# A change to a kernel

A Trainium2 kernel in raw Bass. Each change is traced through the code before it is run; then its result is given, and at the end why.

## The inputs

From the reference program:

~~~python
D_MODEL = 1024
BATCH = 1
SEQ = 256
DEPTH = 2
D_MIX = D_MODEL
CONV_CH = D_MIX // 4
CONV_WIDTH = 31
MLA_HEADS = 6
MLA_NOPE = 64
MLA_ROPE = 32
MLA_V = 64
MLA_Q_RANK = 256
MLA_KV_RANK = 128
DIFF_HEADS = 6
DIFF_HD = 32
DIFF_V = 2 * DIFF_HD
IN_COLS = 2 * CONV_CH + MLA_Q_RANK + MLA_KV_RANK + MLA_ROPE + 3 * DIFF_HEADS * DIFF_V
D_FF = 2816
N_EXPERTS = 8
TOP_K = 2
N_DENSE = (DEPTH + 1) // 2
N_MOE = DEPTH // 2
Q_BLOCK = 128
ROPE_THETA = 10000.0
RMS_EPS = 1e-6
LN_EPS = 1e-5
kernel_name = 'hybrid_conv_mla_diffattn_moe'
_drawn_inputs = setup_inputs
def setup_inputs(seed: int = 0) -> dict:
    key = jax.random.key(seed)
    ks = list(jax.random.split(key, 32))
    def nrm(shape, scale):
        return scale * jax.random.normal(ks.pop(), shape, jnp.float32)
    def gain(shape):
        return 1.0 + nrm(shape, 0.02)
    D, C, L = D_MODEL, CONV_CH, DEPTH
    return {
        'x': nrm((BATCH, SEQ, D), 1.0),
        'attn_norm': gain((L, D)),
        'w_in': nrm((L, D, IN_COLS), D ** -0.5),
        'b_glu': nrm((L, 2 * C), 0.02),
        'w_dw': nrm((L, CONV_WIDTH, C), CONV_WIDTH ** -0.5),
        'b_dw': nrm((L, C), 0.02),
        'conv_ln_g': gain((L, C)),
        'conv_ln_b': nrm((L, C), 0.02),
        'w_pw': nrm((L, C, C), C ** -0.5),
        'b_pw': nrm((L, C), 0.02),
        'q_norm': gain((L, MLA_Q_RANK)),
        'w_uq': nrm((L, MLA_Q_RANK, MLA_HEADS * (MLA_NOPE + MLA_ROPE)), MLA_Q_RANK ** -0.5),
        'kv_norm': gain((L, MLA_KV_RANK)),
        'w_ukv': nrm((L, MLA_KV_RANK, MLA_HEADS * (MLA_NOPE + MLA_V)), MLA_KV_RANK ** -0.5),
        'lambda_q1': nrm((L, DIFF_HD), 0.1),
        'lambda_k1': nrm((L, DIFF_HD), 0.1),
        'lambda_q2': nrm((L, DIFF_HD), 0.1),
        'lambda_k2': nrm((L, DIFF_HD), 0.1),
        'diff_subln': gain((L, DIFF_V)),
        'w_out': nrm((L, D_MIX, D), D_MIX ** -0.5),
        'ffn_norm': gain((L, D)),
        'w_gate_dense': nrm((N_DENSE, D, D_FF), D ** -0.5),
        'w_up_dense': nrm((N_DENSE, D, D_FF), D ** -0.5),
        'w_down_dense': nrm((N_DENSE, D_FF, D), D_FF ** -0.5),
        'w_router': nrm((N_MOE, D, N_EXPERTS), D ** -0.5),
        'w_gate_exp': nrm((N_MOE, N_EXPERTS, D, D_FF), D ** -0.5),
        'w_up_exp': nrm((N_MOE, N_EXPERTS, D, D_FF), D ** -0.5),
        'w_down_exp': nrm((N_MOE, N_EXPERTS, D_FF, D), D_FF ** -0.5),
        'final_norm': gain((D,)),
    }
def setup_inputs(seed=0):
    import zlib
    import numpy as np
    out = dict(_drawn_inputs(seed))
    spreads = {}
    factors = {'b_glu': 3.384,
     'conv_ln_g': 3.262,
     'conv_ln_b': 9.226,
     'q_norm': 8.0,
     'kv_norm': 7.732,
     'final_norm': 26.765,
     'b_pw': 6.217,
     'diff_subln': 4.838,
     'ffn_norm': 3.218}
    for name, (base, spread) in spreads.items():
        noise = np.random.default_rng([zlib.crc32(name.encode()), seed]).standard_normal(out[name].shape)
        drawn = base * np.exp(spread * noise) if base else spread * noise
        out[name] = __import__('jax').numpy.asarray(drawn.astype(out[name].dtype))
    for name, factor in factors.items():
        out[name] = (out[name] * factor).astype(out[name].dtype)
    return out
~~~

## The kernel

This version passes the check below. Parts that the changes do not touch are left out, as marked.

~~~python
import math
from contextlib import ExitStack
import numpy as np
import concourse.bass as bass
from concourse import mybir
ALU = mybir.AluOpType
ACT = mybir.ActivationFunctionType
AX = mybir.AxisListType
F32 = mybir.dt.float32
F32R = mybir.dt.float32r
I32 = mybir.dt.int32
U32 = mybir.dt.uint32
P = 128
D = 1024
T = 256
TT = T // P
KT = D // P
# ... lines 18 to 22 left out
HEADS = 6
# ... lines 24 to 27 left out
NE = 8
# ... lines 29 to 40 left out
FC = 256
NCH = FF // FC
NFF = 3 * NCH
PIECE = 2048
RAW_A, RAW_M, SPLIT = 4, 11, 3
NA = 2 * (NIN + NOUT) + NFF
ITEMS_MAX = NE + 3
LAYER_PIECE0 = [0, NIN + NOUT + NFF]
# ... lines 49 to 58 left out
CA = 5
CS_U = 5
CS_TAPS = CS_U - 1 + TAPS * 2
# ... lines 62 to 68 stand in the diff
SETUP_V = 5 + 2 * LAYERS + HEADS
def ff_order():
    order = [("G", 0), ("U", 0)]
    for c in range(1, NCH):
        order += [("G", c), ("U", c), ("D", c - 1)]
# ... lines 74 to 77 left out
K_ID = 0
K_U = K_ID + P
K_IOTA = K_U + P
# ... lines 81 to 109 left out
def build(nc, a, out):
    with ExitStack() as ctx:
        region = [ctx]
        def sb(name, shape, dt=F32):
            return region[0].enter_context(nc.sbuf_tensor(name, shape, dt))
        def sem(name):
            return ctx.enter_context(nc.semaphore(name))
        bank = [ctx.enter_context(nc.psum_tensor(f"bank{i}", [P, 512], F32)) for i in range(8)]
# ... lines 118 to 121 left out
        xn = sb("xn", [P, TT, D])
        hT_hi = sb("hT_hi", [P, KT, T], F32R)
        hT_lo = sb("hT_lo", [P, KT, T], F32R)
# ... lines 125 to 129 left out
        ms = sb("ms", [P, TT])
        rstd = sb("rstd", [P, TT])
        half_neg = sb("half_neg", [P, 2 * HEADS])
# ... lines 133 to 140 stand in the diff
        w_uq = sb("w_uq", [P, 2, HEADS * QD])
        w_ukv = sb("w_ukv", [P, HEADS * KVD])
        tabs = sb("tabs", [P, K_END2])
# ... lines 144 to 192 left out
        mixers.close()
        region[0] = ctx
        raw_m = sb("raw_m", [P, RAW_M - RAW_A, PIECE])
# ... lines 196 to 201 stand in the diff
        idf = sb("idf", [P, TT, NE])
        gap = sb("gap", [P, TT])
        e2 = sb("e2", [P, TT])
        w_top = sb("w_top", [P, 3, TT])
        oh = sb("oh", [P, 2, TT, NE])
        gw = sb("gw", [P, 2, TT, NE])
        chosen = sb("chosen", [P, TT, NE])
        less1 = sb("less1", [P, TT, NE])
        pos = sb("pos", [P, TT, NE])
        pos_m = sb("pos_m", [P, TT, NE])
        pos_hi = sb("pos_hi", [P, TT, NE])
        cnt = sb("cnt", [P, NE])
# ... lines 214 to 219 left out
        it_i = sb("it_i", [P, 4], I32)
        pos_item = sb("pos_item", [P, TT, ITEMS_MAX + 1])
        g_item = sb("g_item", [P, TT, ITEMS_MAX + 1])
        p_col = sb("p_col", [P, TT])
        g_col = sb("g_col", [P, TT])
        onehot = sb("onehot", [P, TT, P], F32R)
        onehot_t = sb("onehot_t", [P, TT, P], F32R)
# ... lines 227 to 230 left out
        sel_hi = hT_hi[:, 0:4, :].rearrange("p a b -> p (a b)").rearrange("p (k s) -> p k s", k=KT)
        sel_lo = hT_lo[:, 0:4, :].rearrange("p a b -> p (a b)").rearrange("p (k s) -> p k s", k=KT)
        y_hi = hT_hi[:, 4:8, :].rearrange("p a b -> p (a b)")
        y_lo = hT_lo[:, 4:8, :].rearrange("p a b -> p (a b)")
        ident = consts[:, K_ID:K_ID + P]
        upper = consts[:, K_U:K_U + P]
        iota = consts[:, K_IOTA:K_IOTA + P]
# ... lines 238 to 247 left out
        gfin_in = sem("gfin_in")
# ... lines 249 to 254 left out
        setup_v = sem("setup_v")
        setup_a = sem("setup_a")
# ... lines 257 to 260 left out
        hT_mm = sem("hT_mm")
        hThi_done = sem("hThi_done")
        hTlo_done = sem("hTlo_done")
# ... lines 264 to 285 left out
        x_upd = sem("x_upd")
# ... lines 287 to 291 left out
        route_mm = sem("route_mm")
        route_v = sem("route_v")
        route_a = sem("route_a")
# ... lines 295 to 309 stand in the diff
        trunk_uses = [len(range(s, NA, RAW_A)) if s < RAW_A else 0 for s in range(RAW_M)]
        def expert_slot(i, j):
            s = j % RAW_M
            tile = raw_a[:, s, :] if s < RAW_A else raw_m[:, s - RAW_A, :]
            return tile, raw_in[s], 16 * (trunk_uses[s] + j // RAW_M + 1) + i * (16 * NFF // RAW_M)
        def in_piece_view(t, p):
            c = IN_PIECES[p][1]
            return t[:, 0:KT * c].rearrange("p (k n) -> p k n", k=KT)
        def ff_src(wg, wu, wd, kind, c):
            if kind == "D":
                return wd[c * FC:(c + 1) * FC, :].rearrange("(k p) n -> p k n", p=P)
            w = wg if kind == "G" else wu
# ... lines 322 to 343 left out
        def _(sp):
# ... lines 345 to 379 left out
            def expert_loads(e, i, first):
                for j, (kind, c) in enumerate(ORDER):
# ... lines 382 to 389 left out
                    if kind == "D":
                        src = a["w_down_exp"][0][one, c * FC:(c + 1) * FC, :].rearrange("e (k p) n -> p (e k) n", p=P)
                    else:
                        w = a["w_gate_exp" if kind == "G" else "w_up_exp"][0]
                        src = w[one, :, c * FC:(c + 1) * FC].rearrange("e (k p) n -> p (e k) n", p=P)
# ... lines 395 to 399 left out
            n_items = sp.value_load(it_i[0:1, 0:1], min_val=NE, max_val=ITEMS_MAX)
# ... lines 401 to 406 left out
        def _(pool):
# ... lines 408 to 416 left out
            pool.dma_start(wr[:], a["w_router"][0].rearrange("(k p) e -> p k e", p=P)).then_inc(params_in, 16)
# ... lines 418 to 427 left out
            for l in range(LAYERS):
                norm_pow(2 * l)
                if l > 0:
                    pool.wait_ge(x_upd, 8)
                    nc.gpsimd.memset(u_pad[:], 0.0).then_inc(const_set, 1)
                pool.wait_ge(od_step, OD_STEPS * l + 5)
                nc.gpsimd.tensor_tensor(o_rstd[:].rearrange("p h t -> p (h t)"), o_ms[:].rearrange("p h t -> p (h t)"),
                                        half_neg[:], ALU.pow).then_inc(od_pow, 1)
                if l == LAYERS - 1:
# ... lines 437 to 442 stand in the diff
            norm_pow(2 * LAYERS)
        def hi_of(n):
            return hi_ring[:, n % SPLIT, :]
# ... lines 446 to 448 left out
        def _(act):
            A = nc.scalar.activation
            def split(n):
# ... lines 452 to 456 left out
                A(hi_of(n)[:, 0:w], t[:, 0:w], ACT.Copy).then_inc(hi_ready, 1)
            def split_expert(i, j):
                t, s, v = expert_slot(i, j)
                act.wait_ge(s, v)
                act.wait_ge(piece_used, NA + j - SPLIT + 1 + i * NFF)
                A(hi_of(NA + j), t, ACT.Copy).then_inc(hi_ready, 1)
            def norm_squares(j, upd=None):
                for t in range(TT):
                    if upd is None:
                        act.wait_ge(x_in[t], 16)
                    else:
                        act.wait_ge(x_upd, upd + 2 * t + 2)
                    A(xn[:, t, :], x[:, t, :], ACT.Square, accum_out=ss[:, t:t + 1]).then_inc(sumsq, 1)
            def norm_evac(j, g0):
                for k in range(KT):
                    if k % 2 == 0:
                        act.wait_ge(hT_mm, 4 * j + k // 2 + 1)
                    A(hT_hi[:, k, :], bank[k // 2][:, (k % 2) * T:(k % 2 + 1) * T], ACT.Copy,
# ... lines 475 to 480 left out
            A(vecs[:], bank[4][:, 0:V_END], ACT.Copy).then_inc(setup_a, 1)
            act.wait_ge(setup_a, 1)
            for l in range(LAYERS):
# ... lines 484 to 489 left out
                norm_evac(2 * l, V_ATTN + KT * l)
                split(n0 + 2)
                if l == 0:
                    act.wait_ge(setup_t, 2)
# ... lines 494 to 500 stand in the diff
                    ins.then_inc(mid_act, 1)
                for p in range(NIN):
# ... lines 503 to 509 left out
                    elif p == 1:
                        if l == 0:
                            act.wait_ge(setup_v, 1)
# ... lines 513 to 516 left out
                    elif p == 2:
                        A(cq[:], b[:].rearrange("p (c t) -> p c t", c=2), ACT.Copy)
# ... lines 519 to 597 left out
                for m, r3 in enumerate((2, 1, 0)):
                    act.wait_ge(yT_mm, 3 * l + m + 1)
                    A(hT_hi[:, 2 + 2 * r3:4 + 2 * r3, :], bank[r3][:].rearrange("p (c t) -> p c t", c=2),
                      ACT.Copy).then_inc(cat_hi, 1)
# ... lines 602 to 604 left out
                if l == 0:
# ... lines 606 to 609 left out
                    for j, (kind, c) in enumerate(ORDER):
                        if j + 2 < NFF:
                            split(f0 + j + 2)
                        if kind == "U":
                            act.wait_ge(piece_used, dense_done("U", c))
# ... lines 615 to 618 left out
                            for f in range(2):
                                act.wait_ge(prod_done, 2 * c + f + 1)
                                if c >= 2:
                                    act.wait_ge(piece_used, dense_done("D", c - 2))
# ... lines 623 to 654 stand in the diff
                    tc = transposed_after(kind, c)
                    if tc is not None:
                        act.wait_ge(act_t, tc + 1 + i * NCH)
                        if tc >= 2:
                            act.wait_ge(piece_used, expert_done(i, "D", tc - 2))
                        A(m_hi[:, tc % 2, :, :], bank[2 + tc % 2][:, 0:2 * P].rearrange("p (f s) -> p f s", f=2),
                          ACT.Copy).then_inc(act_hi, 1)
                gather_evac(i + 1)
# ... lines 663 to 668 stand in the diff
            act.dma_start(out.rearrange("b (t p) d -> p (b t) d", p=P)[:, 0, :], xn[:, 0, :]).then_inc(out_sent, 16)
            act.dma_start(out.rearrange("b (t p) d -> p (b t) d", p=P)[:, 1, :], xn[:, 1, :]).then_inc(out_sent, 16)
        @block.vector
        def _(dve):
            V = nc.vector
            def split(n):
                w = trunk_width.get(n, PIECE)
                dve.wait_ge(hi_ready, n + 1)
                V.tensor_tensor(lo_of(n)[:, 0:w], raw_slot(n)[0][:, 0:w], hi_of(n)[:, 0:w].bitcast(F32),
                                ALU.subtract).then_inc(lo_ready, 1)
            def split_expert(i, j):
                dve.wait_ge(hi_ready, NA + j + 1 + i * NFF)
                V.tensor_tensor(lo_of(NA + j), expert_slot(i, j)[0], hi_of(NA + j).bitcast(F32),
                                ALU.subtract).then_inc(lo_ready, 1)
            def norm_ms(j):
                for t in range(TT):
                    dve.wait_ge(sumsq, TT * j + t + 1)
                    V.tensor_scalar(ms[:, t:t + 1], ss[:, t:t + 1], 1.0 / D, RMS_EPS, ALU.mult, ALU.add
                                    ).then_inc(ms_ready, 1)
            def norm_rows(j):
                for t in range(TT):
                    dve.wait_ge(rstd_ready, TT * j + t + 1)
                    V.tensor_scalar(xn[:, t, :], x[:, t, :], rstd[:, t:t + 1], None, ALU.mult).then_inc(xn_ready, 1)
            def norm_evac(j, g0):
                for k in range(KT):
                    dve.wait_ge(hThi_done, KT * j + 2 * (k // 2) + 2)
                    V.scalar_tensor_tensor(hT_lo[:, k, :], bank[k // 2][:, (k % 2) * T:(k % 2 + 1) * T],
                                           vecs[:, g0 + k:g0 + k + 1], hT_hi[:, k, :].bitcast(F32),
                                           ALU.mult, ALU.subtract).then_inc(hTlo_done, 1)
            def add_to_x(done, a, banks):
                for q in range(4):
# ... lines 700 to 704 left out
                    V.tensor_tensor(x[:, t, n * 512:(n + 1) * 512], x[:, t, n * 512:(n + 1) * 512], banks[q][:],
                                    ALU.add).then_inc(x_upd, 1)
# ... lines 707 to 709 left out
            dve.wait_ge(setup_a, 1)
            V.tensor_scalar(neg_vecs[:], vecs[:], -1.0, None, ALU.mult).then_inc(setup_v, 1)
            for l in range(LAYERS):
# ... lines 713 to 719 left out
                norm_evac(2 * l, V_ATTN + KT * l)
                split(n0 + 2)
                def setup():
                    dve.wait_ge(params_in, 16 * N_PARAMS)
                    V.tensor_tensor(lam_prod[:], lam_in[:, 0:4:2], lam_in[:, 1:4:2], ALU.mult).then_inc(setup_v, 1)
                    dve.wait_ge(setup_v, 2)
                    V.tensor_reduce(lam_dot[:], lam_prod[:], AX.X, ALU.add).then_inc(setup_v, 1)
                    for h in range(HEADS):
# ... lines 728 to 734 stand in the diff
                def setup_lambda():
                    dve.wait_ge(setup_a, 4)
                    V.tensor_tensor(neg_lam[:], lam_exp[:, 1], lam_exp[:, 0], ALU.subtract).then_inc(setup_v, 1)
                    dve.wait_ge(setup_v, SETUP_V - LAYERS)
                    for m in range(LAYERS):
                        li = 0.8 - 0.6 * math.exp(-0.3 * m)
                        V.tensor_scalar(neg_lam[:, m:m + 1], neg_lam[:, m:m + 1], -li, None, ALU.add).then_inc(setup_v, 1)
# ... lines 742 to 818 left out
                def normalise(g):
# ... lines 820 to 829 left out
                    src = bank[5 + g % 2][:, 0:P * un].rearrange("p (u t d) -> p u t d", u=un, t=2)
# ... lines 831 to 837 left out
                    else:
                        h0 = u0 - 2 * HEADS
# ... lines 840 to 899 left out
                for m, r3 in enumerate((2, 1, 0)):
# ... lines 901 to 903 left out
                    V.tensor_tensor(hT_lo[:, 2 + 2 * r3:4 + 2 * r3, :], bank[r3][:].rearrange("p (c t) -> p c t", c=2),
                                    hT_hi[:, 2 + 2 * r3:4 + 2 * r3, :].bitcast(F32), ALU.subtract).then_inc(cat_lo, 1)
# ... lines 906 to 908 left out
                if l == 0:
# ... lines 910 to 913 left out
                    for j, (kind, c) in enumerate(ORDER):
                        if j + 2 < NFF:
                            split(f0 + j + 2)
                        if kind == "U":
                            for f in range(2):
# ... lines 919 to 921 left out
                                V.tensor_tensor(d_prod[:, c % 2, f, :], bank[(c % 2) * 2 + f][:, T:2 * T],
                                                d_sg[:, c % 2, f, :], ALU.mult).then_inc(prod_done, 1)
                            for f in range(2):
                                dve.wait_ge(act_hi, 2 * c + f + 1)
                                V.tensor_tensor(d_lo[:, c % 2, f, :], d_prod[:, c % 2, f, :],
                                                d_hi[:, c % 2, f, :].bitcast(F32), ALU.subtract).then_inc(act_lo, 1)
# ... lines 928 to 937 stand in the diff
                ins.then_inc(route_v, 1)
# ... lines 939 to 945 stand in the diff
            assert rv[0] == RV_GAP
            for t in range(TT):
                step(V.max_index(idx[:, t, :], m8[:, t, :], lg[:, t, :]), wait=t == TT - 1)
            step(V.tensor_copy(idf[:], idx[:]))
            for t in range(TT):
                for m in range(2):
                    step(V.tensor_scalar(oh[:, m, t, :], iota[:, 0:NE], idf[:, t, m:m + 1], None, ALU.is_equal),
                         wait=False)
# ... lines 954 to 959 stand in the diff
            step(V.tensor_tensor(w_top[:, 1, :], e2[:], w_top[:, 0, :], ALU.mult))
            for t in range(TT):
# ... lines 962 to 980 stand in the diff
                     wait=False)
            step(V.tensor_scalar(it_f[:, 0:1], incl[:, NE - 1:NE], float(NE), None, ALU.add))
            m = 0
            for j in range(3):
                for t in range(TT):
                    for src, dst in ((pos_hi, pos_item), (g_item, g_item)):
                        step(V.tensor_tensor_reduce(junk[:, m, :], sel[:, j, :], src[:, t, 0:NE], 1.0, 0.0, ALU.mult,
                                                    ALU.add, dst[:, t, NE + j:NE + j + 1]), wait=False)
                        m += 1
                step(V.tensor_tensor_reduce(junk[:, m, :], sel[:, j, :], iota[:, 0:NE], 1.0, 0.0, ALU.mult, ALU.add,
                                            it_f[:, 1 + j:2 + j]), wait=False)
# ... lines 992 to 1023 stand in the diff
                        if c >= 2:
# ... lines 1025 to 1030 stand in the diff
                        V.tensor_tensor(m_lo[:, tc % 2, :, :], bank[2 + tc % 2][:, 0:2 * P].rearrange("p (f s) -> p f s", f=2),
                                        m_hi[:, tc % 2, :, :].bitcast(F32), ALU.subtract).then_inc(act_lo, 1)
                    if kind == "U" and c == 5:
                        dve.wait_ge(onehot_tmm, i + 1)
                        dve.wait_ge(x_upd, XU0 + 4 * i)
                        V.tensor_copy(g_col[:], g_item[:, :, bass.ds(i, 1)].rearrange("p t o -> p (t o)")
                                      ).then_inc(route_v, 1)
# ... lines 1038 to 1056 stand in the diff
                dve.wait_ge(rstd_ready, 4 * TT + t + 1)
                V.scalar_tensor_tensor(xn[:, t, :], x[:, t, :], rstd[:, t:t + 1], g_bc[:], ALU.mult, ALU.mult
                                       ).then_inc(xn_ready, 1)
        @block.tensor
        def _(pe):
            M = nc.tensor.matmul
            def mm3(o, lh, ll, rh, rl, start, stop):
                M(o, lh, rh, start=start, stop=False)
                M(o, lh, rl, start=False, stop=False)
                return M(o, ll, rh, start=False, stop=stop)
            def norm_transposes(j):
                for t in range(TT):
                    pe.wait_ge(xn_ready, TT * j + t + 1)
                    for b in range(4):
                        for kk in range(2):
                            k = 2 * b + kk
                            r = nc.tensor.transpose(bank[b][:, kk * T + t * P:kk * T + (t + 1) * P],
                                                    xn[:, t, k * P:(k + 1) * P], ident)
                        if t == TT - 1:
                            r.then_inc(hT_mm, 1)
            pe.wait_ge(early_in, 16 * N_EARLY)
            pe.wait_ge(const_set, 5)
            for l in range(LAYERS):
                n0 = LAYER_PIECE0[l]
                norm_transposes(2 * l)
                if l == 0:
                    nc.tensor.transpose(bank[4][:, 0:V_END], vec_rows[:], ident[0:V_END, 0:V_END]).then_inc(setup_t, 1)
# ... lines 1084 to 1095 left out
                def project(p):
# ... lines 1097 to 1112 left out
                    else:
                        for t in range(TT):
                            for k in range(KT):
                                tok = slice(t * P, (t + 1) * P)
# ... lines 1117 to 1246 left out
                if l == 0:
                    f0 = n0 + NIN + NOUT
                    for j, (kind, c) in enumerate(ORDER):
# ... lines 1250 to 1252 left out
                        if kind == "D":
# ... lines 1254 to 1257 left out
                            for f, q in order:
                                t, nn = q // 2, q % 2
                                tok = slice(t * P, (t + 1) * P)
                                r = mm3(bank[4 + q][:], d_hi[:, c % 2, f, tok], d_lo[:, c % 2, f, tok],
# ... lines 1262 to 1266 left out
                        else:
                            if kind == "G" and c >= 2:
                                pe.wait_ge(prod_done, 2 * (c - 1))
                            for f in range(2):
                                o = bank[(c % 2) * 2 + f][:, 0:T] if kind == "G" else bank[(c % 2) * 2 + f][:, T:2 * T]
                                for k in range(KT):
                                    if j == 0 and f == 0:
                                        pe.wait_ge(hTlo_done, KT + max(k + 1, 2))
# ... lines 1275 to 1288 stand in the diff
            M(bank[5][:, NE:2 * NE], ones[:], chosen[:, 0, :], start=True, stop=False)
# ... lines 1290 to 1298 stand in the diff
                            for t in range(TT):
# ... lines 1300 to 1305 stand in the diff
                for f in range(2):
# ... lines 1307 to 1317 stand in the diff
                    if kind == "D":
                        if c == NCH - 1:
                            transpose_act(i, c)
                            pe.wait_ge(onehot_tdone, i + 1)
                            gather(i + 1)
                        pe.wait_ge(act_lo, GU0 + c + 1 + i * NCH)
                        for f in range(2):
                            for n in range(2):
                                r = mm3(bank[4 + n][:], m_hi[:, c % 2, f, :], m_lo[:, c % 2, f, :],
# ... lines 1327 to 1359 stand in the diff
def kernel(**inputs):
    import concourse.bacc as bacc
    from concourse.bass_utils import run_bass_kernel_spmd as run
# ... lines 1363 to 1365 left out
    a = {name: nc.dram_tensor(f"in_{name}", v.shape, F32, kind="ExternalInput").ap() for name, v in arrays.items()}
    out = nc.dram_tensor("out", (1, T, D), F32, kind="ExternalOutput").ap()
    build(nc, a, out)
    r = run(nc, [{f"in_{name}": v for name, v in arrays.items()}], core_ids=[0])
    return r.results[0]["out"]
~~~

## The check

Each version is built for the chip and then run in the instruction-level simulator with its race detector on. The run must end, and the outputs must be finite and agree with the reference within bounds. A version can fail by a data race, a semaphore race, a deadlock, NaN or inf, wrong values, a read of memory that it has not written, or a refusal by the build. The simulator fills memory that was never written with NaN and refuses most reads of bytes that still belong to an earlier tile.

## Change 1, to the kernel above

~~~diff
--- before.py
+++ after.py
@@ -62,7 +62,7 @@
 CS_CENTRED = CS_TAPS + 1
 CS_NORMED = CS_CENTRED + 1
 CS = CS_NORMED + 3
-RV_GAP, RV_CHOSEN = 4, 12
+RV_GAP, RV_CHOSEN = 5, 13
 GU0 = 2 * NCH
 XU0 = 12
 CR = 8
@@ -133,8 +133,7 @@
         eps_rms = sb("eps_rms", [P, 1])
         eps_ln = sb("eps_ln", [P, 1])
         wr = sb("wr", [P, KT, NE])
-        wr_hi = sb("wr_hi", [P, KT, NE], F32R)
-        wr_lo = sb("wr_lo", [P, KT, NE], F32R)
+        wr_parts = sb("wr_parts", [P, KT, 2, NE], F32R)
         mixers = ExitStack()
         region[0] = mixers
         w_pw = sb("w_pw", [P, 2, CONV])
@@ -196,6 +195,7 @@
         ht_hi = sb("ht_hi", [P, TT, D], F32R)
         ht_lo = sb("ht_lo", [P, TT, D], F32R)
         g_bc = sb("g_bc", [P, D])
+        lg_t = sb("lg_t", [2 * NE, T])
         lg = sb("lg", [P, TT, NE])
         m8 = sb("m8", [P, TT, NE])
         idx = sb("idx", [P, TT, NE], U32)
@@ -295,15 +295,17 @@
         items_ready = sem("items_ready")
         onehot_done = sem("onehot_done")
         gather_mm = sem("gather_mm")
-        gather_hi = sem("gather_hi")
-        gather_lo = sem("gather_lo")
+        gathered = sem("gathered")
         onehot_tmm = sem("onehot_tmm")
         onehot_tdone = sem("onehot_tdone")
         yhi_done = sem("yhi_done")
         ylo_done = sem("ylo_done")
         scat_mm = sem("scat_mm")
+        logits_mm = sem("logits_mm")
+        logits_out = sem("logits_out")
         h_rows = sem("h_rows")
         ht_split = sem("ht_split")
+        ht_lo_done = sem("ht_lo_done")
         block = ctx.enter_context(nc.Block())
         def raw_slot(n):
             return raw_a[:, n % RAW_A, :], raw_in[n % RAW_A], 16 * (n // RAW_A + 1)
@@ -437,6 +439,10 @@
                     pool.wait_ge(x_upd, 12)
                     pool.dma_start(g_bc[:], a["ffn_norm"][l:l + 1, :].broadcast_to([P, D])).then_inc(gfin_in, 16)
                 norm_pow(2 * l + 1)
+            pool.wait_ge(gfin_in, 16)
+            pool.wait_ge(hT_mm, 16)
+            for t in range(TT):
+                nc.gpsimd.tensor_tensor(xn[:, t, :], xn[:, t, :], g_bc[:], ALU.mult).then_inc(h_rows, 1)
             pool.wait_ge(h_rows, 2)
             pool.dma_start(g_bc[:], a["final_norm"].rearrange("(o d) -> o d", o=1).broadcast_to([P, D])
                            ).then_inc(gfin_in, 16)
@@ -494,7 +500,7 @@
                     A(dw[:], bank[7][:, 0:2 * LAYERS * TAPS].rearrange("p (c w) -> p c w", c=2),
                       ACT.Copy).then_inc(setup_a, 1)
                     act.wait_ge(params_in, 16 * N_PARAMS)
-                    A(wr_hi[:], wr[:], ACT.Copy).then_inc(setup_a, 1)
+                    A(wr_parts[:, :, 0, :], wr[:], ACT.Copy).then_inc(setup_a, 1)
                 def mid(g):
                     act.wait_ge(mid_mm, MID * l + g + 1)
                 def mid_inc(ins):
@@ -623,32 +629,33 @@
                                 A(d_hi[:, c % 2, f, :], d_prod[:, c % 2, f, :], ACT.Copy).then_inc(act_hi, 1)
                 else:
                     norm_evac(3, V_FFN + KT)
-            act.wait_ge(h_rows, 2)
-            A(ht_hi[:], xn[:], ACT.Copy).then_inc(ht_split, 1)
+            split_expert(0, 0)
+            act.wait_ge(logits_mm, 1)
+            A(lg_t[:], bank[4][0:2 * NE, 0:T], ACT.Copy).then_inc(logits_out, 1)
+            for t in range(TT):
+                act.wait_ge(h_rows, t + 1)
+                A(ht_hi[:, t, :], xn[:, t, :], ACT.Copy).then_inc(ht_split, 1)
             act.wait_ge(route_v, RV_GAP)
             A(e2[:], gap[:], ACT.Exp).then_inc(route_a, 1)
-            split_expert(0, 0)
             split_expert(0, 1)
             def gather_evac(i):
-                for h in range(2):
+                for h in range(4):
                     act.wait_ge(gather_mm, 4 * i + h + 1)
-                    A(sel_hi[:, 4 * h:4 * h + 4, :], bank[6 + h][:].rearrange("p (k s) -> p k s", k=4),
-                      ACT.Copy).then_inc(gather_hi, 1)
-            gather_evac(0)
-            act.wait_ge(items_ready, 1)
-            n_items = act.value_load(it_i[0:1, 0:1], min_val=NE, max_val=ITEMS_MAX)
-            with act.Fori(0, n_items) as i:
+                    part, b = (sel_hi, bank[6 + h]) if h < 2 else (sel_lo, bank[h - 2])
+                    h0 = 4 * (h % 2)
+                    A(part[:, h0:h0 + 4, :], b[:].rearrange("p (k s) -> p k s", k=4), ACT.Copy).then_inc(gathered, 1)
+            def item(i, more):
                 for j, (kind, c) in enumerate(ORDER):
-                    if j + 2 < NFF:
+                    if j + 2 < NFF or more is True:
                         split_expert(i, j + 2)
                     else:
-                        with act.If(i < n_items - 1):
+                        with act.If(more):
                             split_expert(i, j + 2)
                     if kind == "U":
                         act.wait_ge(piece_used, expert_done(i, "U", c))
                         act.wait_ge(prod_done, GU0 + c - 1 + i * NCH)
                         A(m_sg[:, c % 2, :], bank[c % 2][:, 0:FC], ACT.Silu).then_inc(sg_done, 1)
-                    if kind == "U" and c == 1:
+                    if kind == "G" and c == 2:
                         act.wait_ge(onehot_tmm, i + 1)
                         A(onehot_t[:], bank[6][:, 0:TT * P].rearrange("p (t s) -> p t s", t=TT),
                           ACT.Copy).then_inc(onehot_tdone, 1)
@@ -663,6 +670,12 @@
                 act.wait_ge(piece_used, expert_done(i, "D", NCH - 1))
                 for h in range(2):
                     A(y_hi[:, h * 512:(h + 1) * 512], bank[4 + h][:], ACT.Copy).then_inc(yhi_done, 1)
+            gather_evac(0)
+            item(0, True)
+            act.wait_ge(items_ready, 1)
+            n_items = act.value_load(it_i[0:1, 0:1], min_val=NE, max_val=ITEMS_MAX)
+            with act.Fori(1, n_items) as i:
+                item(i, i < n_items - 1)
             act.wait_ge(x_upd, XU0 + n_items * 4)
             norm_squares(4)
             act.wait_ge(xn_ready, 5 * TT)
@@ -728,7 +741,7 @@
                         slope = 2.0 ** (-8.0 * (h + 1) / HEADS)
                         V.scalar_tensor_tensor(bias[:, h, :], dist, -slope, mask, ALU.mult, ALU.add).then_inc(setup_v, 1)
                     dve.wait_ge(setup_a, 3)
-                    V.tensor_tensor(wr_lo[:], wr[:], wr_hi[:].bitcast(F32), ALU.subtract).then_inc(setup_v, 1)
+                    V.tensor_tensor(wr_parts[:, :, 1, :], wr[:], wr_parts[:, :, 0, :].bitcast(F32), ALU.subtract).then_inc(setup_v, 1)
                     for m in range(LAYERS):
                         li = 0.8 - 0.6 * math.exp(-0.3 * m)
                         V.tensor_scalar(subln[:, m], subln[:, m], 1.0 - li, None, ALU.mult).then_inc(setup_v, 1)
@@ -928,10 +941,11 @@
                     add_to_x(dense_done("D", NCH - 1), 1, bank[4:8])
                 else:
                     norm_evac(3, V_FFN + KT)
-            dve.wait_ge(gfin_in, 16)
-            dve.wait_ge(hT_mm, 16)
-            for t in range(TT):
-                V.tensor_tensor(xn[:, t, :], xn[:, t, :], g_bc[:], ALU.mult).then_inc(h_rows, 1)
+            def split_rows(t):
+                dve.wait_ge(ht_split, t + 1)
+                V.tensor_tensor(ht_lo[:, t, :], xn[:, t, :], ht_hi[:, t, :].bitcast(F32), ALU.subtract
+                                ).then_inc(ht_lo_done, 1)
+            split_expert(0, 0)
             rv = [0]
             def step(ins, wait=True):
                 rv[0] += 1
@@ -939,7 +953,9 @@
                 if wait:
                     dve.wait_ge(route_v, rv[0])
             dve.wait_ge(route_mm, 1)
-            step(V.tensor_copy(lg[:], bank[4][:, 0:TT * NE].rearrange("p (t e) -> p t e", t=TT)))
+            parts = bank[4][:, T:T + TT * 2 * NE].rearrange("p (t m e) -> p t m e", t=TT, m=2)
+            step(V.tensor_copy(lg[:], parts[:, :, 1]))
+            step(V.tensor_tensor(lg[:], lg[:], parts[:, :, 0], ALU.add))
             for t in range(TT):
                 step(V.max(m8[:, t, :], lg[:, t, :]), wait=t == TT - 1)
             step(V.tensor_tensor(gap[:], m8[:, :, 1], m8[:, :, 0], ALU.subtract), wait=False)
@@ -954,6 +970,24 @@
             dve.wait_ge(route_v, rv[0])
             step(V.tensor_tensor(chosen[:], oh[:, 0], oh[:, 1], ALU.add), wait=False)
             assert rv[0] == RV_CHOSEN
+            step(V.tensor_scalar(less1[:], chosen[:], -1.0, None, ALU.add), wait=False)
+            step(V.memset(pos_item[:], -1.0), wait=False)
+            step(V.memset(g_item[:], 0.0))
+            dve.wait_ge(route_mm, 2)
+            step(V.tensor_tensor(pos[:], bank[5][:, 0:TT * NE].rearrange("p (t e) -> p t e", t=TT), chosen[:],
+                                 ALU.mult))
+            step(V.tensor_tensor(pos_item[:, :, 0:NE], pos[:], less1[:], ALU.add))
+            def make_onehot(i):
+                V.tensor_copy(p_col[:], pos_item[:, :, bass.ds(i, 1)].rearrange("p t o -> p (t o)")
+                              ).then_inc(onehot_done, 1)
+                dve.wait_ge(onehot_done, 1 + i * 3)
+                for t in range(TT):
+                    V.tensor_scalar(onehot[:, t, :], iota, p_col[:, t:t + 1], None, ALU.is_equal
+                                    ).then_inc(onehot_done, 1)
+            make_onehot(0)
+            for t in range(TT):
+                split_rows(t)
+            split_expert(0, 1)
             dve.wait_ge(route_a, 1)
             step(V.tensor_scalar(w_top[:, 2, :], e2[:], 1.0, None, ALU.add))
             step(V.reciprocal(w_top[:, 0, :], w_top[:, 2, :]))
@@ -962,19 +996,11 @@
                 for m in range(2):
                     step(V.tensor_scalar(gw[:, m, t, :], oh[:, m, t, :], w_top[:, m, t:t + 1], None, ALU.mult),
                          wait=False)
-            step(V.tensor_scalar(less1[:], chosen[:], -1.0, None, ALU.add), wait=False)
-            step(V.memset(pos_item[:], -1.0), wait=False)
-            step(V.memset(g_item[:], 0.0))
+            step(V.tensor_copy(cnt[:], bank[5][:, TT * NE:3 * NE]))
             step(V.tensor_tensor(g_item[:, :, 0:NE], gw[:, 0], gw[:, 1], ALU.add), wait=False)
-            dve.wait_ge(route_mm, 2)
-            step(V.tensor_copy(pos[:], bank[5][:, 0:TT * NE].rearrange("p (t e) -> p t e", t=TT)), wait=False)
-            step(V.tensor_copy(cnt[:], bank[5][:, TT * NE:3 * NE]))
-            step(V.tensor_tensor(pos[:], pos[:], chosen[:], ALU.mult), wait=False)
             step(V.tensor_scalar(over[:], cnt[:], float(P), None, ALU.is_gt))
-            step(V.tensor_tensor(pos_m[:], pos[:], less1[:], ALU.add), wait=False)
             step(V.tensor_tensor_scan(incl[:], ones[:, 0:NE], over[:], 0.0, ALU.mult, ALU.add))
-            step(V.tensor_copy(pos_item[:, :, 0:NE], pos_m[:]), wait=False)
-            step(V.tensor_scalar(pos_hi[:], pos_m[:], -float(P), None, ALU.add), wait=False)
+            step(V.tensor_scalar(pos_hi[:], pos_item[:, :, 0:NE], -float(P), None, ALU.add), wait=False)
             step(V.tensor_tensor(rank[:], incl[:], over[:], ALU.subtract))
             for j in range(3):
                 step(V.scalar_tensor_tensor(sel[:, j, :], rank[:], float(j), over[:], ALU.is_equal, ALU.mult),
@@ -992,32 +1018,19 @@
                 m += 1
             dve.wait_ge(route_v, rv[0])
             V.tensor_copy(it_i[:], it_f[:]).then_inc(items_ready, 1)
-            def make_onehot(i):
-                V.tensor_copy(p_col[:], pos_item[:, :, bass.ds(i, 1)].rearrange("p t o -> p (t o)")
-                              ).then_inc(onehot_done, 1)
-                dve.wait_ge(onehot_done, 1 + i * 3)
-                for t in range(TT):
-                    V.tensor_scalar(onehot[:, t, :], iota, p_col[:, t:t + 1], None, ALU.is_equal
-                                    ).then_inc(onehot_done, 1)
-            def gather_evac(i):
-                for h in range(2):
-                    dve.wait_ge(gather_mm, 4 * i + 3 + h)
-                    V.tensor_copy(sel_lo[:, 4 * h:4 * h + 4, :], bank[h][:].rearrange("p (k s) -> p k s", k=4)
-                                  ).then_inc(gather_lo, 1)
-            make_onehot(0)
-            dve.wait_ge(ht_split, 1)
-            V.tensor_tensor(ht_lo[:], xn[:], ht_hi[:].bitcast(F32), ALU.subtract).then_inc(ht_split, 1)
-            split_expert(0, 0)
-            split_expert(0, 1)
-            gather_evac(0)
-            dve.wait_ge(items_ready, 1)
-            n_items = dve.value_load(it_i[0:1, 0:1], min_val=NE, max_val=ITEMS_MAX)
-            with dve.Fori(0, n_items) as i:
+            def scatter_add(i, q):
+                t, n = q // 2, q % 2
+                dve.wait_ge(scat_mm, 4 * i + q + 1)
+                dve.wait_ge(x_upd, XU0 - 3 + q + 4 * i)
+                xs = x[:, t, n * 512:(n + 1) * 512]
+                V.scalar_tensor_tensor(xs, bank[6 + q % 2][:], g_col[:, t:t + 1], xs, ALU.mult, ALU.add
+                                       ).then_inc(x_upd, 1)
+            def item(i, more, first=False):
                 for j, (kind, c) in enumerate(ORDER):
-                    if j + 2 < NFF:
+                    if j + 2 < NFF or more is True:
                         split_expert(i, j + 2)
                     else:
-                        with dve.If(i < n_items - 1):
+                        with dve.If(more):
                             split_expert(i, j + 2)
                     if kind == "U":
                         dve.wait_ge(sg_done, GU0 + c + 1 + i * NCH)
@@ -1025,6 +1038,9 @@
                             dve.wait_ge(act_t, c - 1 + i * NCH)
                         V.tensor_tensor(m_prod[:, c % 2, :], bank[c % 2][:, FC:2 * FC], m_sg[:, c % 2, :],
                                         ALU.mult).then_inc(prod_done, 1)
+                    if not first and c <= 1 and kind == ("U", "G")[c]:
+                        scatter_add(i - 1, 2 * c)
+                        scatter_add(i - 1, 2 * c + 1)
                     tc = transposed_after(kind, c)
                     if tc is not None:
                         dve.wait_ge(act_hi, GU0 + tc + 1 + i * NCH)
@@ -1038,19 +1054,17 @@
                         dve.wait_ge(gather_mm, 4 + 4 * i)
                         dve.wait_ge(onehot_done, 3 + 3 * i)
                         make_onehot(i + 1)
-                gather_evac(i + 1)
+                        dve.wait_ge(route_v, rv[0] + 1 + i)
                 for h in range(2):
                     dve.wait_ge(yhi_done, 2 * i + 1 + h)
                     V.tensor_tensor(y_lo[:, h * 512:(h + 1) * 512], bank[4 + h][:],
                                     y_hi[:, h * 512:(h + 1) * 512].bitcast(F32), ALU.subtract).then_inc(ylo_done, 1)
-                dve.wait_ge(route_v, rv[0] + 1 + i)
-                for q in range(4):
-                    t, n = q // 2, q % 2
-                    dve.wait_ge(scat_mm, 4 * i + q + 1)
-                    dve.wait_ge(x_upd, XU0 - 3 + q + 4 * i)
-                    xs = x[:, t, n * 512:(n + 1) * 512]
-                    V.scalar_tensor_tensor(xs, bank[6 + q % 2][:], g_col[:, t:t + 1], xs, ALU.mult, ALU.add
-                                           ).then_inc(x_upd, 1)
+            item(0, True, first=True)
+            n_items = dve.value_load(it_i[0:1, 0:1], min_val=NE, max_val=ITEMS_MAX)
+            with dve.Fori(1, n_items) as i:
+                item(i, i < n_items - 1)
+            for q in range(4):
+                scatter_add(n_items - 1, q)
             norm_ms(4)
             dve.wait_ge(gfin_in, 32)
             for t in range(TT):
@@ -1275,14 +1289,17 @@
                                     r = mm3(o, wh[:, k, f * P:(f + 1) * P], wl[:, k, f * P:(f + 1) * P],
                                             hT_hi[:, k, :], hT_lo[:, k, :], k == 0, k == KT - 1)
                             r.then_inc(piece_used, 1)
-            pe.wait_ge(hTlo_done, 4 * KT)
             pe.wait_ge(setup_v, SETUP_V)
+            for k in range(KT):
+                pe.wait_ge(hTlo_done, 3 * KT + k + 1)
+                w = wr_parts[:, k].rearrange("p m e -> p (m e)")
+                M(bank[4][0:2 * NE, 0:T], w, hT_hi[:, k, :], start=k == 0, stop=False)
+                r = M(bank[4][0:2 * NE, 0:T], w, hT_lo[:, k, :], start=False, stop=k == KT - 1)
+            r.then_inc(logits_mm, 1)
+            pe.wait_ge(logits_out, 1)
             for t in range(TT):
-                tok = slice(t * P, (t + 1) * P)
-                for k in range(KT):
-                    for m, (lh, rh) in enumerate([(hT_hi, wr_hi), (hT_hi, wr_lo), (hT_lo, wr_hi), (hT_lo, wr_lo)]):
-                        r = M(bank[4][:, t * NE:(t + 1) * NE], lh[:, k, tok], rh[:, k, :],
-                              start=k == 0 and m == 0, stop=k == KT - 1 and m == 3)
+                r = nc.tensor.transpose(bank[4][:, T + t * 2 * NE:T + (t + 1) * 2 * NE], lg_t[:, t * P:(t + 1) * P],
+                                        ident[0:2 * NE, 0:2 * NE])
             r.then_inc(route_mm, 1)
             pe.wait_ge(route_v, RV_CHOSEN)
             M(bank[5][:, 0:NE], upper, chosen[:, 0, :], start=True, stop=True)
@@ -1290,9 +1307,11 @@
             M(bank[5][:, NE:2 * NE], upper, chosen[:, 1, :], start=False, stop=True)
             M(bank[5][:, 2 * NE:3 * NE], ones[:], chosen[:, 0, :], start=True, stop=False)
             M(bank[5][:, 2 * NE:3 * NE], ones[:], chosen[:, 1, :], start=False, stop=True).then_inc(route_mm, 1)
-            def gather(i):
+            def gather(i, first=False):
                 pe.wait_ge(onehot_done, 3 + 3 * i)
-                for src, b0 in ((ht_hi, 6), (ht_lo, 0)):
+                for src, b0, parts_done in ((ht_hi, 6, ht_split), (ht_lo, 0, ht_lo_done)):
+                    if first:
+                        pe.wait_ge(parts_done, TT)
                     for h in range(2):
                         for kk in range(4):
                             k = 4 * h + kk
@@ -1300,6 +1319,16 @@
                                 r = M(bank[b0 + h][:, kk * P:(kk + 1) * P], src[:, t, k * P:(k + 1) * P],
                                       onehot[:, t, :], start=t == 0, stop=t == TT - 1)
                         r.then_inc(gather_mm, 1)
+            def scatter(i, q):
+                t, n = q // 2, q % 2
+                if q < 2:
+                    pe.wait_ge(ylo_done, 2 * i + n + 1)
+                else:
+                    pe.wait_ge(x_upd, XU0 + q - 1 + 4 * i)
+                b = bank[6 + q % 2]
+                M(b[:], onehot_t[:, t, :], y_hi[:, n * 512:(n + 1) * 512], start=True, stop=False)
+                M(b[:], onehot_t[:, t, :], y_lo[:, n * 512:(n + 1) * 512], start=False, stop=True
+                  ).then_inc(scat_mm, 1)
             def transpose_act(i, c):
                 pe.wait_ge(prod_done, GU0 + c + 1 + i * NCH)
                 pe.wait_ge(act_lo, GU0 + c - 1 + i * NCH)
@@ -1307,11 +1336,7 @@
                     r = nc.tensor.transpose(bank[2 + c % 2][:, f * P:(f + 1) * P], m_prod[:, c % 2, f * P:(f + 1) * P],
                                             ident)
                 r.then_inc(act_t, 1)
-            pe.wait_ge(ht_split, 2)
-            gather(0)
-            pe.wait_ge(items_ready, 1)
-            n_items = pe.value_load(it_i[0:1, 0:1], min_val=NE, max_val=ITEMS_MAX)
-            with pe.Fori(0, n_items) as i:
+            def item(i, first=False):
                 for j, (kind, c) in enumerate(ORDER):
                     pe.wait_ge(lo_ready, NA + j + 1 + i * NFF)
                     wh, wl = ff_view(hi_of(NA + j), kind), ff_view(lo_of(NA + j), kind)
@@ -1327,33 +1352,32 @@
                                         wh[:, f, n * 512:(n + 1) * 512], wl[:, f, n * 512:(n + 1) * 512],
                                         c == 0 and f == 0, c == NCH - 1 and f == 1)
                     else:
-                        if kind == "G" and c == 0:
-                            pe.wait_ge(gather_hi, 2 + 2 * i)
-                            pe.wait_ge(gather_lo, 2 + 2 * i)
-                        elif kind == "G" and c >= 2:
+                        if kind == "G" and c >= 2:
                             pe.wait_ge(prod_done, GU0 + c - 1 + i * NCH)
                         o = bank[c % 2][:, 0:FC] if kind == "G" else bank[c % 2][:, FC:2 * FC]
                         for k in range(KT):
+                            if kind == "G" and c == 0 and k % 4 == 0:
+                                pe.wait_ge(gathered, 3 + k // 4 + 4 * i)
                             r = mm3(o, sel_hi[:, k, :], sel_lo[:, k, :], wh[:, k, :], wl[:, k, :], k == 0, k == KT - 1)
                     r.then_inc(piece_used, 1)
                     if kind == "G" and c >= 1:
                         transpose_act(i, c - 1)
-                    if kind == "U" and c == 1:
+                    if not first and c <= 1 and kind == ("U", "G")[c]:
+                        scatter(i - 1, 2 * c)
+                        scatter(i - 1, 2 * c + 1)
+                    if kind == "G" and c == 2:
                         pe.wait_ge(x_upd, XU0 + 4 * i)
                         for t in range(TT):
                             r = nc.tensor.transpose(bank[6][:, t * P:(t + 1) * P], onehot[:, t, :].bitcast(F32), ident)
                         r.then_inc(onehot_tmm, 1)
-                for q in range(4):
-                    t, n = q // 2, q % 2
-                    if q < 2:
-                        pe.wait_ge(gather_hi, 4 + 2 * i)
-                        pe.wait_ge(ylo_done, 2 * i + n + 1)
-                    else:
-                        pe.wait_ge(x_upd, XU0 + q - 1 + 4 * i)
-                    b = bank[6 + q % 2]
-                    M(b[:], onehot_t[:, t, :], y_hi[:, n * 512:(n + 1) * 512], start=True, stop=False)
-                    M(b[:], onehot_t[:, t, :], y_lo[:, n * 512:(n + 1) * 512], start=False, stop=True
-                      ).then_inc(scat_mm, 1)
+            gather(0, first=True)
+            item(0, first=True)
+            pe.wait_ge(items_ready, 1)
+            n_items = pe.value_load(it_i[0:1, 0:1], min_val=NE, max_val=ITEMS_MAX)
+            with pe.Fori(1, n_items) as i:
+                item(i)
+            for q in range(4):
+                scatter(n_items - 1, q)
 _INS = ["x", "attn_norm", "w_in", "b_glu", "w_dw", "b_dw", "conv_ln_g", "conv_ln_b", "w_pw", "b_pw", "q_norm", "w_uq",
         "kv_norm", "w_ukv", "lambda_q1", "lambda_k1", "lambda_q2", "lambda_k2", "diff_subln", "w_out", "ffn_norm",
         "w_gate_dense", "w_up_dense", "w_down_dense", "w_router", "w_gate_exp", "w_up_exp", "w_down_exp", "final_norm"]
~~~

### Trace

1. Hunks in diff order.
- Constants: `RV_GAP, RV_CHOSEN` become 5, 13.
- `wr_hi`, `wr_lo` (256 B each) become `wr_parts` [P,8,2,8], 512 B. `lg_t` [16,256] F32 adds 1 KiB.
- Semaphores: `gathered`, `logits_mm`, `logits_out` and `ht_lo_done` replace or join the old ones.
- Pool: multiplies `xn` by `g_bc`, incrementing `h_rows`.
- ACT: writes `wr_parts[:, :, 0, :]`; `split_expert(0, 0)` comes first; `lg_t` is copied from bank 4; `ht_hi` is done per t; `gather_evac` covers four banks; `item(0)` is peeled off the loop.
- DVE: `wr_parts` half 1; logits summed from two parts; `less1`, `pos_item`, `pos` and `make_onehot(0)` moved ahead of the `route_a` wait; `split_rows`; scatter moved into the next item; the `items_ready` wait is removed.
- PE: transposed router matmul, transposes into bank 4, `gather` with first-trip waits, deferred `scatter`, `item(0)` peeled.

2. Constants. The steps are copy 1, add 2, two `max` 3 and 4, gap 5 (`RV_GAP` 5). Then come two `max_index` 7, `idf` 8, four `oh` 12, chosen 13 (`RV_CHOSEN` 13). Both asserts hold.

3. `wr_parts`. ACT writes half 0 before `setup_a` 3. DVE waits `setup_a` 3 and writes half 1 with a `setup_v` increment. PE waits `SETUP_V` before reading. Both halves have a writer first, and each slice covers 8 elements of 16. The combined size equals that of the two old tensors.

4. `lg_t`. It has one writer, ACT, after `logits_mm`, and PE reads it after `logits_out`. It reuses mixer-region bytes; by then norm 3's transposes have consumed the x produced from the mixers. The growth is 1 KiB and the total cannot be formed from the printed lines.

5. Pool rows. Pool waits `gfin_in` 16 and `hT_mm` 16 (four norms of four increments), so PE has finished reading `xn` and DVE's `xn` writes precede that through `xn_ready`. GpSimd touches SBUF only. `g_bc` is reloaded after `h_rows` 2. Ordered.

6. Router matmuls. For k = 0 PE waits `hTlo_done` 25, for k = 7 it waits 32; each implies the matching `hT_hi` column block. The output is bank 4, partitions 0 to 15, columns 0 to 255. DVE and ACT evacuate banks 0 to 3 meanwhile, so no bank is shared. The rows are w_hi and w_lo parts, each times hi+lo of h. ACT reads, then PE transposes [16,128] with a 16×16 identity into columns 256 to 287 after `logits_out`. DVE reads those columns after `route_mm` 1. The add has a single PSUM input, as the Trainium skill's PSUM page requires, and the `lg` copy is waited for before it.

7. `split_expert(0, 0)` now precedes the logits on ACT. It waits for the raw load and `piece_used` ≥ NA-2. Could SP hold the first expert load until `items_ready`, which now depends on this ACT instruction? SP lines 395 to 399 are left out, so this cannot be settled from the print. The printed waits themselves form no cycle.

8. Moved routing lines on DVE. In order:
- `dve.wait_ge(route_v, rv[0])` with rv = 12, covering the `oh` writes;
- `step(V.tensor_tensor(chosen[:], oh[:, 0], oh[:, 1], ALU.add), wait=False)`, increment to 13;
- `step(V.tensor_scalar(less1[:], chosen[:], -1.0, None, ALU.add), wait=False)`.

Is `chosen` complete when `less1` reads it? `step` waits only if `wait` is true, and the first call passes `wait=False`. Between the two stands only a Python `assert`, which emits nothing. In the old order `chosen` was followed by `step(V.tensor_scalar(w_top[:, 2, :], ...))`, whose wait to the then-current count covered `chosen` long before `less1`. The move took `less1` ahead of every such wait.

The Trainium skill's VectorE page says that the drain does not make a same-engine read after write safe: with no semaphore between consecutive ops it measured stale reads. Here the ops are adjacent and the operand is only 16 elements per partition. Nothing orders the write of `chosen` before the read.

9. Do the neighbours hold? `less1` and the memset of `pos_item` are unwaited, but the `g_item` memset waits at 16, which covers them. `pos` reads `chosen` after that wait and is waited for itself; `pos_item[:, :, 0:NE]` follows and is waited for. `make_onehot(0)` waits `onehot_done` 1 before it reads `p_col`. `gw` is unwaited, then `cnt` waits, then `g_item` reads `gw`. `pos_hi` and `rank` are covered by the wait after `rank`. So the chosen to less1 pair is the only open read here.

10. `it_i` on DVE. The `items_ready` wait before DVE's `value_load` is gone. Item 0 contains `dve.wait_ge(route_v, rv[0] + 1 + i)` for a later DVE instruction (`g_col`), and ACT-mediated waits follow. VectorE's queue is FIFO, so a completion of the later `g_col` copy stands behind the `it_i` copy. This is a weaker point than step 8.

11. Gather banks. First trip: PE waits `onehot_done` 3 and `ht_split` 2 and writes banks 6 and 7, then waits `ht_lo_done` 2 and writes banks 0 and 1, with `gather_mm` 1 to 4. ACT evacuates each with `gathered` 1 to 4. Item 0's G0 waits `gathered` 3 for k = 0 and 4 for k = 4; bank 0 is free at 3, and bank 1 is first used by G1 after 4. For i = 1 these are 7 and 8. The last item still gathers once with the extra column of `pos_item`, filled with -1.

12. Deferred scatter, i = 1. At U0 PE waits `ylo_done` 1 and 2 and writes banks 6 and 7, already evacuated through `gathered` 8. DVE adds q 0 and 1 after U0's product. At G1 PE waits `x_upd` 13 for q = 2 and 14 for q = 3, which DVE has supplied; DVE adds them at G1. At G2 PE waits `x_upd` 16, then transposes into bank 6, and ACT overwrites `onehot_t` after `onehot_tmm`, behind the last scatter matmul. `g_col` is rewritten at U5 after `x_upd` 16. Banks 4 and 5 are rewritten by D0 after the `ylo_done` waits. After the loop, four scatters finish item n-1. No cycle appears.

13. Weighing. Step 8 is an unordered write and read of the same SBUF bytes on every schedule, because no wait exists in the program. It precedes any wrong value in `pos_item`, which a stale `less1` could also cause. The `items_ready` removal and the unseen SP lines are only possible faults. The forecast is a data race on `chosen` between its add and the `less1` instruction.

Verdict before the run: it fails with a data race (chance of passing: 7 in 100).

### Result

The version failed with a data race.

~~~text
RaceCondition: Single-core race (core 0)
READ(chosen) without proper synchronization with prior op WRITE(chosen) which is DVE instruction #522, but this READ is only synchronized with DVE instructions through #521.
Prior Instruction I-3389 : DVE TensorTensor wait:S[route_v]>=12 out=[dt.float32@chosen_set:[[16, 128], [1, 16]]] in=[dt.float32@oh_set:[[32, 128], [1, 16]], dt.float32@oh_set+16:[[32, 128], [1, 16]]] op=AluOpType.add  update:S[route_v]++1
Current Instruction I-3390 : DVE TensorScalarPtr out=[dt.float32@less1_set:[[16, 128], [1, 16]]] in=[dt.float32@chosen_set:[[16, 128], [1, 16]], -1] op0=AluOpType.add reverse0=False op1=AluOpType.bypass reverse1=False apply_transpose=False is_tensor_scalar_addr=False is_scalar_tensor_tensor=False is_tensor_tensor_scan=False negate_second_output=False  update:S[route_v]++1
~~~

## Why change 1 failed

Another version passed the same check. Against the failing version (the hunks that bear on the fault; 7 others are left out):

~~~diff
--- before.py
+++ after.py
@@ -968,7 +968,7 @@
                     step(V.tensor_scalar(oh[:, m, t, :], iota[:, 0:NE], idf[:, t, m:m + 1], None, ALU.is_equal),
                          wait=False)
             dve.wait_ge(route_v, rv[0])
-            step(V.tensor_tensor(chosen[:], oh[:, 0], oh[:, 1], ALU.add), wait=False)
+            step(V.tensor_tensor(chosen[:], oh[:, 0], oh[:, 1], ALU.add))
             assert rv[0] == RV_CHOSEN
             step(V.tensor_scalar(less1[:], chosen[:], -1.0, None, ALU.add), wait=False)
             step(V.memset(pos_item[:], -1.0), wait=False)
~~~

`step` waits only when `wait` is true. `step(V.tensor_tensor(chosen[:], oh[:, 0], oh[:, 1], ALU.add), wait=False)` raises `route_v` to 13 and issues no wait. The next printed line, `assert rv[0] == RV_CHOSEN`, emits no instruction. `less1`, an unwaited `step`, then reads `chosen`. In the message I-3389 carries only `wait:S[route_v]>=12`, its own operands' wait, and I-3390 carries none; DVE is known finished through #521, while the write is #522.

In the kernel before the change, `less1` stood after `step(V.tensor_scalar(w_top[:, 2, :], ...))`. There `chosen` was count 12 and that waiting step was count 13, so the write was covered. The change moved `less1` ahead of that wait.

The repair drops `wait=False` on `chosen`, so DVE waits for 13 before `less1`. That cures the missing order.

The rule comes from the message and the VectorE skill page: the drain after each op does not make a same-engine read after write safe. The page measured stale values on trn2 for adjacent ops without a semaphore, so a chip is likely harmed too; this pair was not run there.

The trace in hindsight. Step 8 decided it, and its cause is the one the message names: `chosen` written at 13, read by `less1` with no wait.

Step 11 is false: "the extra column of `pos_item`, filled with -1" holds only for 11 items. With fewer, column `NE + j` receives a sum of products with a zero `sel`, so 0.

Step 7's doubt about a deadlock, which rested on left-out SP lines, is not settled by what is printed: the failing run reports only the race, and 7 hunks of the passing version are left out. Step 4 could not form the space total.

The passing version differs in 7 further hunks that are not printed; what the failing version would do after curing `chosen` alone is not run.

To carry over. When an instruction is moved earlier on VectorE, list the waits it used to stand behind, and check that each operand's last writer is still waited for, above all a writer issued with `wait=False`.
